# Re-pacing of the operand-form generator over the first heads, and the matching schedule of the first set's weight load and add

A Trainium2 kernel in Tile, reviewed for correctness before it was run.

## The reference

~~~python
import math
import jax, jax.numpy as jnp
from jax import lax
import numpy as np
D_MODEL = 2048
BATCH = 1
SEQ = 256
DEPTH = 1
N_HEADS = 16
QK_NOPE_DIM = 128
ROPE_DIM = 64
V_HEAD_DIM = 128
Q_LORA_RANK = 512
KV_LORA_RANK = 512
MLA_WIDTH = N_HEADS * V_HEAD_DIM
CONV_WIDTH = D_MODEL
CONV_K = 3
ROPE_THETA = 10000.0
RMS_EPS = 1e-6
BLOCK_Q = 128
IN_SPLIT = [
    Q_LORA_RANK,
    KV_LORA_RANK,
    ROPE_DIM,
    MLA_WIDTH,
    CONV_WIDTH,
    CONV_WIDTH,
    CONV_WIDTH,
    CONV_WIDTH,
    D_MODEL,
    D_MODEL,
]
IN_TOTAL = sum(IN_SPLIT)
kernel_name = "hybrid_mla_shortconv_gated_merge"
def _rmsnorm(x, g):
    xf = x.astype(jnp.float32)
    r = lax.rsqrt(jnp.mean(xf * xf, axis=-1, keepdims=True) + RMS_EPS)
    return (xf * r * g.astype(jnp.float32)).astype(x.dtype)
def _rope_tables(positions):
    inv_freq = ROPE_THETA ** (-jnp.arange(0, ROPE_DIM, 2, dtype=jnp.float32) / ROPE_DIM)
    ang = positions.astype(jnp.float32)[..., None] * inv_freq
    return jnp.cos(ang), jnp.sin(ang)
def _apply_rope(x, cos, sin):
    xf = x.astype(jnp.float32)
    x1, x2 = jnp.split(xf, 2, axis=-1)
    out = jnp.concatenate([x1 * cos - x2 * sin, x1 * sin + x2 * cos], axis=-1)
    return out.astype(x.dtype)
def _causal_mla_attention(q_nope, q_rope, k_nope, k_rope, v):
    b, s, h, _ = q_nope.shape
    nb = s // BLOCK_Q
    scale = 1.0 / math.sqrt(QK_NOPE_DIM + ROPE_DIM)
    qn_blocks = q_nope.reshape(b, nb, BLOCK_Q, h, QK_NOPE_DIM).transpose(1, 0, 2, 3, 4)
    qr_blocks = q_rope.reshape(b, nb, BLOCK_Q, h, ROPE_DIM).transpose(1, 0, 2, 3, 4)
    key_pos = jnp.arange(s, dtype=jnp.int32)
    def one_block(args):
        qn, qr, blk = args
        sc = (jnp.einsum('bqhd,bkhd->bhqk', qn, k_nope)
              + jnp.einsum('bqhr,bkr->bhqk', qr, k_rope)).astype(jnp.float32) * scale
        q_pos = blk * BLOCK_Q + jnp.arange(BLOCK_Q, dtype=jnp.int32)
        mask = key_pos[None, :] <= q_pos[:, None]
        sc = jnp.where(mask[None, None], sc, -jnp.inf)
        p = jax.nn.softmax(sc, axis=-1).astype(v.dtype)
        return jnp.einsum('bhqk,bkhd->bqhd', p, v)
    out = lax.map(one_block, (qn_blocks, qr_blocks, jnp.arange(nb, dtype=jnp.int32)))
    return out.transpose(1, 0, 2, 3, 4).reshape(b, s, h, V_HEAD_DIM)
def setup_inputs(seed: int = 0) -> dict:
    key = jax.random.key(seed)
    ks = jax.random.split(key, 16)
    f32 = jnp.float32
    def w(k, shape, fan_in):
        return jax.random.normal(k, shape, f32) * (fan_in ** -0.5)
    def gain(k, n):
        return 1.0 + 0.02 * jax.random.normal(k, (n,), f32)
    x = jax.random.normal(ks[0], (BATCH, SEQ, D_MODEL), f32)
    start = jax.random.randint(ks[1], (BATCH, 1), 0, 1024, dtype=jnp.int32)
    positions = start + jnp.arange(SEQ, dtype=jnp.int32)[None, :]
    return {
        "x": x,
        "positions": positions,
        "pre_norm_g": gain(ks[2], D_MODEL),
        "w_in": w(ks[3], (D_MODEL, IN_TOTAL), D_MODEL),
        "q_a_norm_g": gain(ks[4], Q_LORA_RANK),
        "w_q_b": w(ks[5], (Q_LORA_RANK, N_HEADS * (QK_NOPE_DIM + ROPE_DIM)), Q_LORA_RANK),
        "kv_a_norm_g": gain(ks[6], KV_LORA_RANK),
        "w_kv_b": w(ks[7], (KV_LORA_RANK, N_HEADS * (QK_NOPE_DIM + V_HEAD_DIM)), KV_LORA_RANK),
        "conv_w": w(ks[8], (CONV_K, CONV_WIDTH), CONV_K),
        "w_o_mla": w(ks[9], (MLA_WIDTH, D_MODEL), MLA_WIDTH),
        "w_o_conv": w(ks[10], (CONV_WIDTH, D_MODEL), CONV_WIDTH),
        "w_out": w(ks[11], (D_MODEL, D_MODEL), D_MODEL),
        "post_norm_g": gain(ks[12], D_MODEL),
    }
def reference(x, positions, pre_norm_g, w_in, q_a_norm_g, w_q_b, kv_a_norm_g, w_kv_b,
              conv_w, w_o_mla, w_o_conv, w_out, post_norm_g):
    b, s, _ = x.shape
    cos, sin = _rope_tables(positions)
    for _layer in range(DEPTH):
        h = _rmsnorm(x, pre_norm_g)
        proj = jnp.einsum('bsd,de->bse', h, w_in)
        cuts = [int(c) for c in np.cumsum(IN_SPLIT)[:-1]]
        (q_a, c_kv, k_rope, z_mla, c_in, b_gate, c_gate, z_conv,
         g_mla, g_conv) = jnp.split(proj, cuts, axis=-1)
        q = jnp.einsum('bsr,re->bse', _rmsnorm(q_a, q_a_norm_g), w_q_b)
        q = q.reshape(b, s, N_HEADS, QK_NOPE_DIM + ROPE_DIM)
        q_nope, q_rope = q[..., :QK_NOPE_DIM], q[..., QK_NOPE_DIM:]
        kv = jnp.einsum('bsr,re->bse', _rmsnorm(c_kv, kv_a_norm_g), w_kv_b)
        kv = kv.reshape(b, s, N_HEADS, QK_NOPE_DIM + V_HEAD_DIM)
        k_nope, v = kv[..., :QK_NOPE_DIM], kv[..., QK_NOPE_DIM:]
        q_rope = _apply_rope(q_rope, cos[:, :, None, :], sin[:, :, None, :])
        k_rope = _apply_rope(k_rope, cos, sin)
        attn = _causal_mla_attention(q_nope, q_rope, k_nope, k_rope, v)
        attn = attn.reshape(b, s, MLA_WIDTH) * jax.nn.silu(z_mla)
        y_mla = jnp.einsum('bse,ed->bsd', attn, w_o_mla)
        u = c_gate * c_in
        u_pad = jnp.pad(u, ((0, 0), (CONV_K - 1, 0), (0, 0)))
        conv = sum(conv_w[k] * u_pad[:, k:k + s] for k in range(CONV_K))
        y_conv = jnp.einsum('bse,ed->bsd', b_gate * conv * jax.nn.silu(z_conv), w_o_conv)
        merged = jax.nn.sigmoid(g_mla) * y_mla + jax.nn.sigmoid(g_conv) * y_conv
        out = jnp.einsum('bsd,de->bse', merged, w_out)
        x = x + _rmsnorm(out, post_norm_g)
    return x
_drawn_inputs = setup_inputs
def setup_inputs(seed=0):
    import zlib
    import numpy as np
    out = dict(_drawn_inputs(seed))
    spreads = {}
    factors = {'q_a_norm_g': 8.0, 'kv_a_norm_g': 8.0, 'post_norm_g': 4.103}
    for name, (base, spread) in spreads.items():
        noise = np.random.default_rng([zlib.crc32(name.encode()), seed]).standard_normal(out[name].shape)
        drawn = base * np.exp(spread * noise) if base else spread * noise
        out[name] = __import__('jax').numpy.asarray(drawn.astype(out[name].dtype))
    for name, factor in factors.items():
        out[name] = (out[name] * factor).astype(out[name].dtype)
    return out
~~~

## The kernel before

This version passed the check below.

Parts that the change does not touch are left out, as marked.

~~~python
import math
from contextlib import ExitStack
import numpy as np
import concourse.bass as bass
import concourse.tile as tile
from concourse import mybir
from concourse._compat import with_exitstack
from concourse.masks import make_causal_mask, make_identity
F32 = mybir.dt.float32
F32R = mybir.dt.float32r
I32 = mybir.dt.int32
AF = mybir.ActivationFunctionType
ALU = mybir.AluOpType
PSUM = bass.MemoryType.PSUM
P = 128
S = 256
NT = S // P
D = 2048
KD = D // P
H = 16
DN = 128
DR = 64
DV = 128
R = 512
KR = R // P
HG = 2
NG = H // HG
HV = 4
NV = H // HV
EPS = 1e-6
SCALE = 1.0 / math.sqrt(DN + DR)
MASKED = -3e38
LOWEST = -3.4e38
UNIT = 2048
LINE = 32
HALF = UNIT // 2
SQ = S // 4
XW = S + R
PV = {}
# ... lines 40 to 46 left out
PV_N = _at
# ... lines 48 to 61 left out
FINE = _parts_exact(9, 7)
COARSE = _parts_exact(16, 3)
_terms = [(2.0**29 * c, 0, c) for c in FINE] + [(2.0**14 * c, 1, c) for c in FINE]
TERMS = [(w, c) for m, w, c in sorted(_terms, reverse=True) if m > 2.0**-29]
@with_exitstack
def tile_layer(ctx: ExitStack, tc: tile.TileContext, xw, w0, xb, x, pos, pvec, post_g, wc, wz, wcv, wkr, wqk, wqr, wv, cwr, wsq, out):
# ... lines 68 to 70 left out
    const = ctx.enter_context(tc.tile_pool(name="const", bufs=1))
    top = ctx.enter_context(tc.tile_pool(name="top", bufs=1, side="right"))
    ssq = top.tile([P, NT, LINE // 2], F32, name="ssq")
    part = top.tile([P, LINE], F32, name="part")[:, :NT]
    row_s = [top.tile([P, LINE], F32, name=f"fss{t}")[:, :1] for t in range(NT)]
    row_r = [top.tile([P, LINE], F32, name=f"frr{t}")[:, :1] for t in range(NT)]
    ident = top.tile([P, P], F32, name="ident")
    top.tile([P, 184 - P], F32, name="top_pad")
    wpool = ctx.enter_context(tc.tile_pool(name="wpool", bufs=1))
    psum = ctx.enter_context(tc.tile_pool(name="psum", bufs=1, space=PSUM))
    dram = ctx.enter_context(tc.tile_pool(name="dram", bufs=1, space=bass.MemoryType.DRAM))
# ... lines 82 to 89 left out
    SETS = (1, 2, 3)
    set_unit, set_at = {}, {}
    SLOTS = (
# ... lines 93 to 103 left out
    for h in range(H):
# ... lines 105 to 108 left out
        head = [(h, i) for i in range(4)]
        if h // HV in SETS and h % HV == 1:
            head[2:2] = made[h]
        else:
            head[3:3] = made[h]
        order += (first if h == 0 else []) + head
    for i, j in order:
        if i == "z":
            u_gate[j // 4][j % 4] = add(wz[j // 4, j % 4])
        elif i in ("a", "r", "v"):
            u_grp[i, j] = add({"a": wqk, "r": wqr, "v": wv}[i][j], R if i == "r" else UNIT)
        elif i // 4 in SETS and i % 4 < 2:
            v = i // 4
            block = {"q": wcv[4 * v], "p": wcv[4 * v + 1]}
# ... lines 123 to 132 left out
    PART = (0, 2, 1, 3)
# ... lines 134 to 153 left out
    def load_raw(i):
# ... lines 155 to 158 left out
        if t is None:
            t = wpool.tile([P, UNIT], F32, name=f"raw{i}", tag="raw", bufs=3)
        if i == 0:
            pieces = [(S, XW, w0), (XW, 2 * XW, xb[0])]
        elif i in (1, 2):
            pieces = [(j * XW, (j + 1) * XW, xb[2 * i - 1 + j]) for j in range(2)]
        elif i in u_first:
            pieces = []
        else:
# ... lines 168 to 178 left out
    def split_unit(i):
# ... lines 180 to 184 left out
        if i == u_kr:
            t = t[:, :w].rearrange("p (k c) -> p k c", k=KD)
            for h in range(2):
                both = wpool.tile([P, HALF], F32R, name=f"whi{i}_{h}", tag="whi", bufs=5)
# ... lines 189 to 194 left out
        if i <= u_qa[-1]:
            hi, lo = (wpool.tile([P, HALF], F32R, name=f"{o}{i}", tag=o, bufs=5) for o in ("whi", "wlo"))
# ... lines 197 to 203 left out
        for h in range(0, w, HALF):
            n = min(HALF, w - h)
            if i == u_out[3, 2]:
                both = spool.tile([P, 2, HALF], F32R, name=f"whl{i}_{h}", tag=LAST[len(last_parts)], bufs=1)
                last_parts.append(both)
                hi, lo = both[:, 0, :], both[:, 1, :]
            else:
                hi = wpool.tile([P, HALF], F32R, name=f"whi{i}_{h}", tag="whi", bufs=5)
                lo = wpool.tile([P, HALF], F32R, name=f"wlo{i}_{h}", tag="wlo", bufs=5)
# ... lines 213 to 236 left out
    def bank(name, tag="mm", bufs=2):
        return psum.tile([P, 512], F32, name=name, tag=tag, bufs=bufs)
# ... lines 239 to 262 left out
    pv = const.tile([P, -(-PV_N // LINE) * LINE + S], F32, name="pv")
# ... lines 264 to 268 left out
    const.tile([P, P], F32, name="place")
    mhalf = const.tile([P, 1], F32, name="mhalf")
    nc.gpsimd.memset(mhalf[:, :], -0.5)
    hpi = const.tile([P, 1], F32, name="hpi")
    nc.gpsimd.memset(hpi[:, :], math.pi / 2)
    warm = const.tile([P, 1], F32, name="warm")
# ... lines 275 to 279 left out
    const.tile([P, LINE - 8 + 112 + P], F32, name="const_pad")
    r_x = const.tile([P, S], F32, name="r_x")
    r_both = const.tile([P, LINE], F32, name="r_both")
# ... lines 283 to 285 left out
    hp = main.enter_context(tc.tile_pool(name="hp", bufs=1, reuse_waits="tile"))
    def both_tile(n, i):
        return hp.tile([P, 4, 2 * S], F32R, name=f"{n}_both{i}", tag=f"both{i}", bufs=1)
# ... lines 289 to 296 left out
    fp = fstack.enter_context(tc.tile_pool(name="fp", bufs=1, side="right"))
    def at_tile(name, v, shape=(P, HALF), dt=F32):
        return fp.tile(list(shape), dt, name=name, tag=f"at{v}", bufs=1)
# ... lines 300 to 302 left out
    cv_f = fp.tile([P, KD // 2, S], F32, name="cv_f")
    def other_half(name, shape, dt):
        return fp.tile(shape, dt, name=name, tag="other", bufs=1)
    x_half = other_half("x_half", [P, UNIT], F32)
    bstack = ctx.enter_context(ExitStack())
    bp = bstack.enter_context(tc.tile_pool(name="bp", bufs=1, side="right"))
    estack = main.enter_context(ExitStack())
    early_pool = estack.enter_context(tc.tile_pool(name="early_pool", bufs=1))
    lstack = ctx.enter_context(ExitStack())
    lp = lstack.enter_context(tc.tile_pool(name="lp", bufs=1, side="right"))
    qa = lp.tile([P, KR, 2 * S], F32R, name="qa")
    ckv = lp.tile([P, KR, 2 * S], F32R, name="ckv")
    cos_t = bp.tile([P, S], F32, name="cos_t")
    sin_t = bp.tile([P, S], F32, name="sin_t")
    kr = bp.tile([P, 2, S], F32R, name="kr")
    mask = bp.tile([P, 3 * P], F32, name="mask")
# ... lines 319 to 324 left out
    room = early_pool.tile([P, 3 * HALF], F32, name="room")
    early[u_qa[3]], early[u_qa[4]] = x_tok[0][:, : 2 * XW], x_half[:, : 2 * XW]
    early[u_qa[5]] = room[:, : 2 * XW]
    def temp(name, shape=(P, S), dt=F32, bufs=2, tag=None):
        tag, n = tag or name.rstrip("0123456789_"), shape[-1]
        if n % LINE == 0:
            return bp.tile(list(shape), dt, name=name, tag=tag, bufs=bufs)
        return bp.tile([P, -(-n // LINE) * LINE], dt, name=name, tag=tag, bufs=bufs)[:, :n]
    def turned(src, via, n, far=None, queue=nc.gpsimd):
# ... lines 334 to 336 left out
        if far is None:
            far = dram.tile([P, P * n], F32, name="far", tag=f"far{n}", bufs=4)[:, :]
# ... lines 339 to 372 left out
    def input_norm():
# ... lines 374 to 381 left out
        far = dram.tile([NT, S // NT], F32, name="far_r")
# ... lines 383 to 466 left out
    def latent_norm(name, pss, then=None):
# ... lines 468 to 476 left out
        far = dram.tile([P, NT * R], F32, name=f"far_{name}")
# ... lines 478 to 545 left out
    def group_a(g, together=False):
# ... lines 547 to 549 left out
        q = narrow([f"qn{g}_{j}" for j in range(HG)], w, 0, qa, ({}, {}) if g else (cv2, cv2))
        in_set = h // 4 in SETS and h % 4 < 2
        kws = (cv2, cv2) if in_set else ({"tag": "y", "bufs": 1}, {"tag": "st", "bufs": 1})
        keys = lambda: narrow([f"kn{g}_{j}" for j in range(HG)], w, HG, ckv, kws)
# ... lines 554 to 608 left out
    def softmax(h, sc, wide_sc, behind):
# ... lines 610 to 627 left out
        def second():
            for t in range(NT):
# ... lines 630 to 633 left out
                )
                if h // HV in SETS and h % HV == 0:
                    tc.keep_in_program_order(now)
            nc.vector.reciprocal(rs[:, :], sm[:, :])
# ... lines 638 to 666 left out
    far_cv, far_m = (
        [dram.tile([P, NT * 512], F32, name=f"far_{n}{g}") for g in range(4)] for n in ("cv", "m")
# ... lines 669 to 695 left out
    def channels(h, i):
        if h // 4 in SETS and h % 4 < 2:
            for what, u in u_head[h][i]:
                set_step(h // 4, what, take(u))
# ... lines 700 to 738 left out
            set_part["3"] = at_tile(f"form3_{at}", at, (P, 4, 2, P), F32R)
        tc.keep_in_program_order(
            nc.sync.dma_start(
                out=form_slot(n).rearrange("p k j c -> p (k j c)").bitcast(F32), in_=far_form[n][:, : 8 * P]
            )
        )
    def split_sum(j, name):
        halves = set_s(j) if name == "V7" else [set_t[:, :HALF], set_t[:, HALF:]]
        parts = []
        for h, half in enumerate(halves):
            hi = wpool.tile([P, HALF], F32R, name=f"chi{j}_{name}_{h}", tag="whi", bufs=5)
            lo = wpool.tile([P, HALF], F32R, name=f"clo{j}_{name}_{h}", tag="wlo", bufs=5)
            split_act(hi[:, :], lo[:, :], half)
            parts.append((hi, lo))
        if name in ("V5", "V6"):
            set_add(set_t, wcv[4 * j + (name == "V6"), 1])
        return parts
    SET_BANK = {"X": ("x", 1), "Y": ("y", 1), "Z": ("cv", 2), "W": ("cv", 2)}
    def set_bank(j, b):
        if (j, b) not in set_ps:
            tag, bufs = SET_BANK[b]
            set_ps[j, b] = bank(f"set{j}_{b}", tag=tag, bufs=bufs)
        return set_ps[j, b]
    def set_product(j, f, b, w):
        first = (j, b) not in set_ps
        ps = set_bank(j, b)
        for k in range(4):
            if f in ("5", "3", "6", "7"):
                a = [form_slot(f)[:, k, i, :] for i in range(2)]
            else:
                i, t = {"11": (0, 0), "12": (1, 0), "22": (1, 1)}[f]
                a = [x_both[:, 4 * i + k, o + t * P : o + (t + 1) * P] for o in (0, S)]
            product(ps[:, :], a, w(k, 512), first and k == 0, k == 3, **({} if first else {"skip_group_check": True}))
    def set_copy(j, name, b, dst):
        set_res[j, name] = dst
        tc.keep_in_program_order(nc.scalar.activation(dst, set_ps[j, b][:, :], AF.Copy))
    def set_join(dst, a, b, op):
        nc.vector.tensor_tensor(dst, a, b, op=op)
    def set_step(j, what, w):
        if what == "Q1":
            set_product(j, "11", "X", w)
            set_copy(j, "a", "X", temp("cg", (P, 512), bufs=1)[:, :])
            set_form("7")
        elif what == "V5":
            set_product(j, "5", "Z", w)
            set_copy(j, "c", "Z", cv_t(j, 1))
        elif what == "V6":
            set_product(j, "6", "X", w)
            set_copy(j, "b", "X", cv_t(j, 0))
        elif what == "V3":
            set_product(j, "3", "Z", w)
        elif what == "V7":
            set_product(j, "7", "X", w)
            c = set_res[j, "c"]
            set_join(c, c, set_ps[j, "X"][:, :], ALU.subtract)
            set_join(c, set_ps[j, "W"][:, :], c, ALU.add)
        elif what == "Q2":
            set_product(j, "12", "Y", w)
        elif what == "V4":
            set_product(j, "22", "X", w)
        elif what[0] == "q":
            pss = [set_bank(j, "Z"), set_bank(j, "W")]
            quarter(pss, w, what[1], (None, 2), (1, 0) if what[1] == 2 else (0, 1), skip_group_check=True)
            if what[1] == 3:
                b = set_res[j, "b"]
                set_join(b, set_ps[j, "Z"][:, :], b, ALU.subtract)
        else:
            quarter([set_ps[j, "Y"], set_ps[j, "X"]], w, what[1], (None, None), skip_group_check=True)
            if what[1] == 3:
                a, b, c = (set_res[j, n] for n in "abc")
                nc.vector.scalar_tensor_tensor(c, set_ps[j, "X"][:, :], r_sq[:, 1:2], c, op0=ALU.mult, op1=ALU.mult)
                set_join(a, set_ps[j, "Y"][:, :], a, ALU.add)
                nc.vector.scalar_tensor_tensor(b, a, r_sq[:, 0:1], b, op0=ALU.mult, op1=ALU.mult)
    def channels_done(j, n):
        for t in range(NT):
            ps, r = cv_ps["now"][t], r_col[:, t : t + 1]
            w, u = cv_w[:, t, :], cv_t(j, t)
            if n == 0:
                nc.scalar.activation(u, ps[:, :], AF.Copy, scale=r)
            elif n == 1:
                nc.vector.scalar_tensor_tensor(u, ps[:, :], r, u, op0=ALU.mult, op1=ALU.mult)
            elif n == 2:
                nc.scalar.activation(w, ps[:, :], AF.Copy, scale=r)
            else:
                g = temp("cg", (P, 512), bufs=1)
                nc.scalar.activation(g[:, :], ps[:, :], AF.Silu, scale=r)
                nc.vector.tensor_tensor(w, w, g[:, :], op=ALU.mult)
    def channels_join(j, t):
        u, w = cv_t(j, t), cv_w[:, t, :]
        nc.vector.tensor_tensor(u, u, w, op=ALU.mult)
        via = temp("cw", (P, 512), bufs=2) if t else temp("mv2", (P, 512), bufs=1, tag="mv2x")
        go, _ = turned(u, via, 4, far_cv[j][:, 512 * t : 512 * (t + 1)])
        go()
        return lambda: None
    def taps(j, ts, tiles=None):
        def bring(dst, src):
            tc.keep_in_program_order(nc.gpsimd.dma_start(out=dst, in_=src))
        def tap(d):
            cw = temp("cw", (P, 512), bufs=2)
            bring(cw[:, :], cwr[2 - d : 3 - d, 512 * j : 512 * (j + 1)].to_broadcast([P, 512]))
            return cw
        def join(dst, a, b, op):
            tc.keep_in_program_order(nc.vector.tensor_tensor(dst, a, b, op=op))
        both = []
        for i, t in enumerate(ts):
            u, parts = cv_t(j, t), []
            for d in (1, 2):
                m = tiles and tiles[i]
                m = m[d - 1] if m else temp(f"mv{d}", (P, 512), bufs=1, tag=f"mv{d}x")
                if t:
                    bring(m[:d, :], cv_slots[P - d :, j % 2, 0, :])
                else:
                    tc.keep_in_program_order(nc.gpsimd.memset(m[:d, :], 0.0))
                bring(m[d:, :], u[: P - d, :])
                parts.append(m[:, :])
            both.append((u, parts))
        cws = [tap(d) for d in (1, 2)]
        yield
        for u, parts in both:
            for a, cw in zip(parts, cws):
                join(a, a, cw[:, :], ALU.mult)
            join(parts[0], parts[0], parts[1], ALU.add)
        cw = tap(0)
        yield
        for u, parts in both:
            join(u, u, cw[:, :], ALU.mult)
            join(u, u, parts[0], ALU.add)
        yield
    cv_w = bp.tile([P, NT, 512], F32, name="cv_w")
    KH = KD // 2
    FORMS = ("11", "5", "6", "7", "22", "3", "12")
    far_form = {n: dram.tile([P, KH * 2 * P], F32, name=f"far_form{n}") for n in FORMS}
    def make_forms():
        kq = 2
        keep = tc.keep_in_program_order
        area = room[:, :HALF].rearrange("p (i k s) -> p i k s", i=2, k=kq)
        sums_2 = [room[:, HALF + i * S : HALF + (i + 1) * S].rearrange("p (k c) -> p k c", k=kq) for i in range(2)]
        size = kq * 2 * P
        n_form = 0
        set_part["3"] = at_tile("form3_first", 3, (P, 4, 2, P), F32R)
        for c in range(KH // kq):
            for i in range(2):
                hi, lo = (
                    x_both.tiles[c // 2 * 2 + i][:, c % 2 * kq : c % 2 * kq + kq, o : o + S].bitcast(F32) for o in (0, S)
                )
                keep(nc.vector.tensor_tensor(area[:, i], hi, lo, op=ALU.add))
            yield
            a11, a21 = area[:, 0, :, :P], area[:, 0, :, P:]
            a12, a22 = area[:, 1, :, :P], area[:, 1, :, P:]
            v, w = (f[:, :, :] for f in sums_2)
            for n, o, a, b, op in (
                ("5", v, a21, a22, ALU.subtract), ("7", w, a11, a21, ALU.subtract),
                ("6", v, v, a11, ALU.subtract), ("3", w, a12, v, ALU.add),
            ):
                keep(nc.vector.tensor_tensor(o, a, b, op=op))
                if n != "7" and c < 4 // kq:
                    f = form_slot(n)[:, kq * c : kq * (c + 1)]
                    hi, lo = f[:, :, 0, :], f[:, :, 1, :]
                    f = f.bitcast(F32)
                else:
                    at = 3 * HALF // 2 + n_form % 3 * size
                    n_form += 1
                    f = room[:, at : at + size].rearrange("p (k j c) -> p k j c", k=kq, j=2)
                    hi, lo = f[:, :, 0, :].bitcast(F32R), f[:, :, 1, :].bitcast(F32R)
                keep(nc.scalar.activation(hi, o, AF.Copy))
                keep(nc.vector.tensor_tensor(lo, o, hi.bitcast(F32), op=ALU.subtract))
                yield
                to = far_form[n][:, c * size : (c + 1) * size].rearrange("p (k j c) -> p k j c", k=kq, j=2)
                keep(nc.scalar.dma_start(out=to, in_=f))
        while True:
            yield
    def copied_form(u, n):
        i, t = {"11": (0, 0), "12": (1, 0), "22": (1, 1)}[n]
        w = 4 * 2 * P
        part = x_both.tiles[2 * u + i][:, :, :].rearrange("p k (j t c) -> p t k j c", j=2, t=NT)[:, t]
        to = far_form[n][:, u * w : (u + 1) * w].rearrange("p (k j c) -> p k j c", k=4, j=2)
        tc.keep_in_program_order(nc.scalar.dma_start(out=to, in_=part.bitcast(F32)))
    form, sums = {}, {}
    def bring_form(n):
        tc.keep_in_program_order(
            nc.sync.dma_start(
                out=form[n][:, :, :, :].rearrange("p k j c -> p (k j c)").bitcast(F32), in_=far_form[n][:, :]
            )
        )
    form_steps = make_forms()
    tap, coming, ps_by_head = None, [], {}
    def arrive():
        coming.pop(0)()
    def score(h, later=False):
        made_here = scores(h)
        def start():
            second = made_here(bool(later))
            def end():
                ps_by_head[h], come = second()
                coming.append(come)
            return end
        def rest():
            start()()
        return start if later == "two" else rest if later else rest()
    def form_step(h, i):
        if h < 3:
            for _ in range((3, 2, 2)[i] if h < 3 else 1):
                next(form_steps)
        j = h // 4 + 1
        if h % 4 == 3 and j in SETS:
            if i == 0:
                set_load(j)
            elif i == 1:
                set_add_t(j)
            else:
                if j > SETS[0]:
                    set_form("5")
                if j == SETS[-1]:
                    set_form("3", 0)
    far_at = {v: dram.tile([P, HALF], F32, name=f"far_at{v}") for v in (0, 1)}
    m_raw = []
    def turned_unit(far, both, first, tag=None, queue=nc.sync):
        box = []
        def load():
            name = f"turned_{both.name}{first}"
            if tag:
                t = spool.tile([P, UNIT], F32, name=name, tag=tag, bufs=1)
            else:
                t = wpool.tile([P, UNIT], F32, name=name, tag="raw", bufs=3)
            for i, f in enumerate(far):
                tc.keep_in_program_order(queue.dma_start(out=t[:, i * 1024 : (i + 1) * 1024], in_=f[:, :]))
            box.append(t)
            if tag:
                m_raw.append(t)
        def split(i):
            def go(keep=False):
                for t in range(NT):
                    o = i * 1024 + t * 512
                    split_turned(box[0][:, o : o + 512], both[first + i], t, keep)
            return go
        return [[load if i == 0 else None, split(i), None, None] for i in range(len(far))]
    def split_turned(src, both, t, keep=False):
        ts, lo = slice(t * P, (t + 1) * P), slice(t * P + S, (t + 1) * P + S)
        split_act(quarters(both[:, :, ts]), quarters(both[:, :, lo]), by_rows(src, 4), keep)
    class Late(list):
        def __init__(self, name, make):
            list.__init__(self, [None] * 4)
            self.name, self.make = name, make
        def __getitem__(self, i):
            if list.__getitem__(self, i) is None:
                self[i] = self.make(i)
            return list.__getitem__(self, i)
    at_b, cv_b = (Late(n, lambda i, n=n: both_tile(n, i)) for n in ("at", "cv"))
    def split_branch(i):
        for t in range(NT):
            split_turned(at_t(i)[:, t, :], at_b[i], t, True)
    def at_home(i):
        at_now[i] = at_tile(f"at_back{i}", i)
        tc.keep_in_program_order(nc.sync.dma_start(out=at_now[i][:, :], in_=far_at[i][:, :]))
    cv_u = [u for a, b in ((0, 2), (2, 4)) for u in turned_unit(far_cv[a:b], cv_b, a)]
    for h in range(H):
        v, at = divmod(h, HV)
        if h == H - 2:
            estack.close()
            lstack.close()
            mstack = ctx.enter_context(ExitStack())
            fleft = main.enter_context(tc.tile_pool(name="fleft", bufs=1, reuse_waits="tile"))
            form["11"] = fleft.tile([P, KH, 2, P], F32R, name="form_11", tag="f11", bufs=1)
            for u in range(2):
                early[u_first[u]] = sums["rt", u] = fleft.tile([P, UNIT], F32, name=f"first_rt{u}", tag=f"rt{u}", bufs=1)
            mvp = mstack.enter_context(tc.tile_pool(name="mvp", bufs=1))
            tap = taps(3, (1, 0), [[mvp.tile([P, 512], F32, name=f"mv_{d}") for d in (1, 2)], None])
            next(tap)
        if at == 0:
            for i in range(4):
                gates(v, i)
                if v == 0 and i == 0:
                    ckv_come()
                elif v == 0 and i == 1:
                    key_rope()
                elif v == 0 and i == 2:
                    latent_split("qa", qa, "q_g")
                elif v and i == 0:
                    arrive()
                elif v and i == 1:
                    pt = turn(ps_by_head.pop(h - 1))
                elif v and i == 2:
                    o = values(h - 1, pt)
                    next(o)
                    finish_all(make("v", v))
                    scored = score(h, later="two")
                    finish_all(o)
                if v == 2 and i:
                    copied_form(1, ("11", "12", "22")[i - 1])
                if v in SETS and i == 0:
                    set_load_s(v)
                if v in SETS and i == 3:
                    set_add_s(v, 0)
            if not v:
                copied_form(0, "11")
                latent_split("ckv", ckv, "kv_g")
            gates_done(v)
            if v:
                scored = scored()
            if v in SETS:
                set_add_s(v, 1)
        if h == 0:
            ahead(u_grp["r", 0])
            for i, n in zip(first, ("12", "22", None)):
                finish_all(make(*i))
                if n:
                    copied_form(0, n)
        if h in (6, 10):
            tc.keep_in_program_order(nc.sync.dma_start(out=far_at[h // 4 - 1][:, :], in_=at_now[h // 4 - 1][:, :]))
        channels(h, 0)
        if h == H - 1:
            at_home(1)
        if at == 2:
            score(h)
        if v and at == 0:
            scored()
            arrive()
        form_step(h, 0)
        if h == H - 1:
            next(tap)
        if h == 0:
            score(h)
        if at in (1, 3) and h < H - 1:
            arrive()
        if at == 0:
            coming.append(gates_turn(v, 0))
        channels(h, 1)
        if at == 0:
            arrive()
            coming.append(gates_turn(v, 1))
        else:
            pt = turn(ps_by_head.pop(h - 1))
        if h == H - 1:
            split_branch(0)
        if h == H - 2:
            score(h + 1)
        if at == 2 or at == 3 and h < H - 1:
            next(tap)
        if at == 2:
            arrive()
        form_step(h, 1)
        steps = [make(*i, *([at == 3] if i[0] == "a" else [])) for i in made[h]]
        made_first = v in SETS and at == 1
        if made_first:
            for g in steps:
                next(g)
        channels(h, 2)
        form_step(h, 2)
        if h == H - 1:
            split_branch(1)
            bring_form("11")
        if at:
            steps.append(values(h - 1, pt))
        for g in steps[len(made[h]) if made_first else 0 :]:
            next(g)
        if not at:
            arrive()
            if v:
                coming.append(channels_join(v - 1, 0))
        ahead_by_one = at in (0, 2) and h < H - 2
        if ahead_by_one:
            rest = score(h + 1, later=True)
        finish_all(*(steps if made_first else steps[::-1]))
        if h == H - 1:
            pt = turn(ps_by_head.pop(h))
        channels(h, 3)
        if h == H - 2:
            at_home(0)
        if ahead_by_one:
            rest()
        if at > 1 and h < H - 2:
            next(tap)
        while len(coming) > ahead_by_one and h < H - 1:
            arrive()
        if h == H - 1:
            load_raw(done["raw"])
            split_unit(done["split"])
            done.update(raw=done["raw"] + 1, split=done["split"] + 1)
            finish_all(values(h, pt))
            split_branch(3)
        if at == 3:
            coming.append(channels_join(v, 1))
        if at in (1, 2) and h < H - 3:
            tap = taps(v, (2 - at,))
            next(tap)
    coming.append(channels_join(3, 0))
    while coming:
        arrive()
    mstack.close()
    bstack.close()
    fstack.close()
    right = ctx.enter_context(ExitStack())
    wides = right.enter_context(tc.tile_pool(name="wides", bufs=1, side="right", reuse_waits="tile"))
    spool = right.enter_context(tc.tile_pool(name="spool", bufs=1, side="right", reuse_waits="tile"))
    LAST = ("f5", "f6")
    last_parts = []
    def form_tile(pool, n):
        return pool.tile([P, KH, 2, P], F32R, name=f"form_{n}", tag=f"f{n}", bufs=1)
    def sum_tile(name, tag, u):
        pool = fleft if tag == "rt" else spool
        return pool.tile([P, UNIT], F32, name=name, tag=f"{tag}{u}", bufs=1)
    def first_sums(tag):
        for u in range(2):
            sums[tag, u] = sum_tile(f"first_{tag}{u}", tag, u)
    form["5"] = form_tile(spool, "5")
    first_sums("rb")
    for n in ("3", "12"):
        form[n] = form_tile(spool, n)
    first_sums("rc")
    for n in ("6", "7", "22"):
        form[n] = form_tile(spool, n)
    def wide(name, tag, bufs=1):
        return wides.tile([P, 512], F32, name=name, tag=tag, bufs=bufs)
    kept = {}
    def keep(key, t):
        kept[key] = dram.tile([P, 512], F32, name="kept_" + "_".join(map(str, key)))
# ... lines 1155 to 1229 left out
    def paired(i, n, c, combine):
# ... lines 1231 to 1239 left out
        def split(name, u, src, plus, then):
            def go():
# ... lines 1242 to 1248 left out
                for h in range(2):
                    hi = wpool.tile([P, HALF], F32R, name=f"shi{i}_{name}{u}_{h}", tag="whi", bufs=5)
                    lo = wpool.tile([P, HALF], F32R, name=f"slo{i}_{name}{u}_{h}", tag="wlo", bufs=5)
# ... lines 1252 to 1322 left out
    ORDER = ("Q1", "V5", "V6", "V7", "V3", "V4", "Q2")
# ... lines 1324 to 1331 left out
    M_TAGS = ("f7", "f3", "f22", "f12")
    m_b = Late("m", lambda i: spool.tile([P, 4, 2 * S], F32R, name=f"m_both{i}", tag=M_TAGS[i], bufs=1))
# ... lines 1334 to 1355 left out
    def last_fetches():
        area = spool.tile([P, UNIT], F32, name="m3_area", tag="f6", bufs=1)
# ... lines 1358 to 1371 left out
    AHEAD = 8
# ... lines 1373 to 1426 left out
    set_t = spool.tile([P, UNIT], F32, name="set_t", tag="rb0", bufs=1)
# ... lines 1428 to 1432 left out
    def split_set(name, src):
        parts = []
        for h in range(2):
            hi = wpool.tile([P, HALF], F32R, name=f"ohi_{name}_{h}", tag="whi", bufs=5)
            lo = wpool.tile([P, HALF], F32R, name=f"olo_{name}_{h}", tag="wlo", bufs=5)
# ... lines 1438 to 1453 left out
    def form_split(n, src):
        if n in ("5", "7"):
            set_forms["57"] = set_forms.get("57") or spool.tile([P, 2, 4, 2, P], F32R, name="m_form57", tag="rc1", bufs=1)
            f = set_forms["57"][:, "57".index(n)]
        else:
            set_forms["63"] = set_forms.get("63") or spool.tile([P, 2, 4, 2, P], F32R, name="m_form63", tag="rb1", bufs=1)
# ... lines 1460 to 1479 left out
    BANKS = {"X": ("st", 1), "Y": ("o", 1), "Z": ("cv", 2), "W": ("cv", 2)}
# ... lines 1481 to 1495 left out
    def out_block(c, t, ps):
        cs = slice(512 * c, 512 * c + 512)
        junk = op.tile([P, 512], F32, name=f"junk{c}_{t}", tag="junk", bufs=2)
# ... lines 1499 to 1522 left out
    def finish_by_two(t, ps):
# ... lines 1524 to 1528 left out
        dg = op.tile([P, P], F32, name="dg")
        tc.keep_in_program_order(nc.scalar.activation(dg[:, :], ident[:, :], AF.Copy, scale=rr[:, 0:1]))
        o = op.tile([P, 512], F32, name="o_fin")
# ... lines 1532 to 1620 left out
    for j, (_, mm, after) in enumerate(steps):
# ... lines 1622 to 1625 left out
        if j == 4:
            main.close()
            op = ctx.enter_context(tc.tile_pool(name="op", bufs=1))
            xr = op.tile([P, NT, D], F32, name="xr")
            og = op.tile([P, NT, D], F32, name="og")
            gb = op.tile([P, D], F32, name="gb")
            set_7 = op.tile([P, UNIT], F32, name="set_7")
# ... lines 1633 to 1644 left out
def kernel(x, positions, pre_norm_g, w_in, q_a_norm_g, w_q_b, kv_a_norm_g, w_kv_b,
# ... lines 1646 to 1667 left out
    cols = {
        "pre_g": _feat(arr(pre_norm_g)), "q_g": _feat(arr(q_a_norm_g)), "kv_g": _feat(arr(kv_a_norm_g)),
        "freq": np.tile(freq, 4)[:, None],
# ... lines 1671 to 1701 left out
    for name, a in arrays.items():
        ins[f"{name}_dram"] = a
        args.append(
            nc.dram_tensor(f"{name}_dram", a.shape, mybir.dt.from_np(a.dtype), kind="ExternalInput").ap()
        )
    args.append(nc.dram_tensor("out_dram", (S, D), F32, kind="ExternalOutput").ap())
# ... lines 1708 to 1712 left out
~~~

## The change

The combined and split activation forms that `make_forms` builds are currently finished during heads 0 to 2, in uneven groups of three, two and two steps. The change spreads the same work over heads 0 to 3, with two steps per slot and then one, so that Vector and Scalar work is more even beside the matmuls. Because the generator now runs into head 3, the load and add that prepare the first set move to the last slot of that head. The later sets keep their places.

~~~diff
--- before.py
+++ after.py
@@ -935,18 +935,19 @@
         def rest():
             start()()
         return start if later == "two" else rest if later else rest()
     def form_step(h, i):
-        if h < 3:
-            for _ in range((3, 2, 2)[i] if h < 3 else 1):
+        if h < 4:
+            for _ in range(2 if h < 3 else 1):
                 next(form_steps)
         j = h // 4 + 1
         if h % 4 == 3 and j in SETS:
-            if i == 0:
+            late = j == SETS[0]
+            if i == 2 * late:
                 set_load(j)
-            elif i == 1:
+            if i == 1 + late:
                 set_add_t(j)
-            else:
+            if i == 2:
                 if j > SETS[0]:
                     set_form("5")
                 if j == SETS[-1]:
                     set_form("3", 0)
~~~

## The check

The check is the build for the chip, then a run in the instruction-level simulator with its race detector on. The run must end, and the outputs must be finite and agree with the reference within bounds. The ways it can end:

A. it passes
B. a data race: two accesses to the same memory (SBUF, PSUM or DRAM) that nothing orders, a PSUM bank conflict among them
C. a semaphore race: a wait that different increments can meet, or an increment or clear that is not ordered with a wait and can change what the wait sees
D. deadlock or hang: instructions wait on each other for ever, whether the build finds the cycle, the simulator stops, or the run times out
E. NaN or inf turns up in an output or on the way
F. wrong values: finite, but they differ from the reference by more than the check allows
G. a read of memory that was never written or still holds another tile's data, or an access out of bounds
H. the build refuses the kernel: no space, an operand or instruction that the hardware rules do not allow, or a check of the builder such as low-precision accumulation
I. the chip stops the program with an error

## The review, before the run

**Step count.** `KH // kq` is 8 // 2 = 4 trips. Each trip yields once after the two `area` sums and once in each of the four form steps, so there are 20 yields. Each form's DMA comes after its yield, so the last DMA (form "3", c = 3) needs a 21st `next`. Before: 3 heads × (3 + 2 + 2) = 21. After: 3 × (2 + 2 + 2) + 3 × 1 = 21. The 21st falls at h = 3, i = 2, and the generator then parks in `while True: yield`. No form is lost, and `StopIteration` cannot arise.

**Branch rewrite.** For h = 3, j = 1 and `late` is true. Slots 0 and 1 do nothing for the set. Slot 2 runs `set_load(1)`, then `set_add_t(1)`. For h = 7 and 11, `2 * late` is 0 and `1 + late` is 1, so load, add and the `set_form` calls stay at slots 0, 1 and 2. For h = 15, j = 4 is not in `SETS`.

**`room` reuse.** This is the place that deserves the least trust, because the bodies of `set_load` and `set_add_t` are not shown.
- `make_forms` fills all of `room`: `area` is 0–1023, `sums_2` is 1024–1535, and staging is 1536 plus three areas of 512, up to 3071.
- If `set_t` lies in `room`, a load at slot 0 would now be overwritten by the forms.
- In `form_step` the `next(form_steps)` loop comes first. The last form DMA is therefore traced before `set_load(1)`, and both touch a tracked tile, so the load waits for the reads.
- If `set_t` lies elsewhere, the delay is harmless.

**Load followed at once by add.** `set_add_t` is traced after `set_load` on the same destination, so it waits for the load's completion. The two are adjacent now, which can stall a queue but leaves no access unordered.

**Is set 1 ready in time?** Its steps belong to `h // 4 in SETS and h % 4 < 2`, hence heads 4 and 5. After form_step(3, 2) come `made[3]`, `channels(3, 3)`, the four `gates` of v = 1 and `make("v", 1)`, all before `channels(4, 0)`. With that much in between, `split_sum` should not be traced before the load. `set_load_s` and `set_add_s` already sit in head 4.

**Early consumers of the forms.**
- The resident halves of "5", "6" and "3" use c < 2 and are all written by the 10th `next`.
- The DMA of "7" at c = 1 is issued by the 9th; twelve calls are made by the end of head 1.
- `set_form("7")` reads `far_form[n][:, : 8 * P]`, which is 1024 columns, exactly c = 0 and 1 at 512 each.
- The c = 2 and 3 halves are only stored to DRAM here. The visible full reload, `bring_form`, starts at h = 15.

**Sources.** The generator reads `x_both.tiles[2]` and `[3]` in head 3. `copied_form(1, ...)` at v = 2 reads the same tiles later, so they are still live.

**Slots and deadlock.** The change adds no tile. `form3_first` on tag `at3` is still first written in head 0, at the 5th `next`. `early_pool` closes at h = 14. A load waiting for `room` depends only on form work that precedes it in the code, so it adds no wait backwards. The kept Vector, Scalar and DMA instructions still follow a producer-first order.

**PSUM and numerics.** No bank, accumulation flag or operand changes. The chain through `v` and `w` (5, 7, 6, 3) keeps its order. The staging rotation `n_form % 3` is the same sequence with its reuse tracked. The Trainium skill's DMA page (DMA: Bandwidth & Descriptors) asks for a completion wait between a DMA write and an accumulate on the same bytes; the tracked dependency supplies it.

**Remaining risk.** Hidden code could use `set_t` or `room` between slots 0 and 2 of head 3, or the scheduler could meet a slot conflict under the new order.

Chances: A 87%, B 2%, C 1%, D 3%, E 1%, F 3%, G 1%, H 2%, I 0%.

Forecast: A

## The result

The version passed the check.

## An earlier try

An earlier version of this change produced NaN or inf:

~~~text
NonfiniteError: far_form3_659 has 65536 nan elements, 25%
~~~

From that version to this one:

~~~diff
--- before.py
+++ after.py
@@ -931,19 +931,19 @@
             def end():
                 ps_by_head[h], come = second()
                 coming.append(come)
             return end
         def rest():
             start()()
         return start if later == "two" else rest if later else rest()
     def form_step(h, i):
         if h < 4:
-            for _ in range(2 if h < 3 else (1, 1, 0)[i]):
+            for _ in range(2 if h < 3 else 1):
                 next(form_steps)
         j = h // 4 + 1
         if h % 4 == 3 and j in SETS:
             late = j == SETS[0]
             if i == 2 * late:
                 set_load(j)
             if i == 1 + late:
                 set_add_t(j)
             if i == 2:
~~~

## Which parts matter

Each of these was run through the same check:

- the change without its part at lines 939 to 940 (from `if h < 3:`) of the kernel before: passed the check
- the change without its part at lines 944 to 948 (from `if i == 0:`) of the kernel before: gave wrong values ("output 0 (1, 256, 2048): relative error 1.370e-01 (under 2e-2 is asked for); farthest at (0, 110, 365): -4.200141906738281 for -0.48533332347869873")

## Why

**The step count.** `KH // kq` is 4. Each trip of `make_forms` yields once after its sums and once in each of four form steps, which makes 20 yields. Each form's store to `far_form` stands after its yield, so the store of form "3" in the last trip needs a 21st `next`.

The new pacing, `for _ in range(2 if h < 3 else 1):`, gives 18 calls in heads 0 to 2 and 3 in head 3, which is 21. The old 3, 2, 2 over three heads was also 21.

The earlier try decides this point. Its head 3 used `(1, 1, 0)[i]`, so 20 calls were made. `far_form["3"]` is 128 × 2048 elements, and one trip's store covers 128 × 512 = 65536, which is 25%. The tool reported `far_form3_659 has 65536 nan elements, 25%`. That matches one store that was never issued. One call too few breaks the change.

**The order of set 1 against the generator.** In head 3 the three calls are numbers 19, 20 and 21.
- Call 19 stores form "7" of the last trip and stages form "6".
- Call 20 stores "6", then computes and stages "3".
- Call 21 stores "3".

In the passing version slot 2 runs call 21, then `set_load(j)`, then `set_add_t(j)`. The `next(form_steps)` loop stands above both in `form_step`, so the generator has finished before set 1 is loaded.

The run without the second part put the load after call 19 and the add after call 20, and it gave wrong values, a relative error of 1.370e-01. The run without the first part has all 21 calls done by the end of head 2 with the load still late, and it passed. The load at slot 0 also passed in the kernel before, where the generator ended earlier. So the later load is harmless alone, and the slower pacing gave wrong values without it. By these runs, what clashes is set 1's load or add with the generator calls that then came after it, out of 20 and 21.

**Which memory clashes.** For the last trip, calls 20 and 21 use only `room` and the DRAM forms. Call 20 reads `a12` from `area` (0–1023) and `v` (1024–1279). It writes `w` (1280–1535) and stages "3" at `n_form % 3` = 9 % 3 = 0, columns 1536–2047. Form "6" waits for its store at 8 % 3 = 2, columns 2560–3071.

A 2048-column `set_t` placed anywhere inside the 3072 columns of `room` would meet some of these in both directions. The load would spoil data still to be used, and the forms would spoil loaded weights. Tracked dependencies follow the order in the code, so such an error appears as finite wrong values, which is what the run showed.

**The later sets.** For heads 7 and 11, `late` is false, and load, add and `set_form` keep slots 0, 1 and 2.

**What stays open.** The bodies of `set_load` and `set_add_t` and the place of set 1's buffer are left out, so the overlap with `room` is inferred. No run shows which bytes were damaged. No run shows whether the new pacing saves time.

## On a chip

The Trainium skill's page "DMA: Bandwidth & Descriptors" says an accumulating DMA must wait for the earlier DMA's semaphore on the same bytes. If `set_add_t` is such a DMA, its place directly behind `set_load` rests on that wait, and its body is left out. Nothing shown says whether the new pacing is faster on a chip.

## The review in hindsight

The forecast was right. Two steps decided it: "the last DMA (form "3", c = 3) needs a 21st `next`", which the earlier try with 20 calls bears out, and "If `set_t` lies in `room`, a load at slot 0 would now be overwritten by the forms", which fits the wrong values when the second part was left out. It also saw that the `next` loop stands before the load in slot 2.

One line is wrong, though harmless: "The generator reads `x_both.tiles[2]` and `[3]` in head 3." Those reads occur only in the sums step of a trip. The last trip's sums are call 16, and calls 13 to 18 belong to head 2, so the reads are over before head 3.

The overwriting was given in one direction only. Call 20 still needs `a12`, `v` and the staged "6", so an early load into `room` would also spoil the forms.

## What to carry to other kernels

When a generator's steps are spread differently, count the `next` calls against the yields plus any work after the last yield; here 20 calls lost one store and 21 were complete. Then find what was scheduled behind the generator's old end and check whether it shares memory with the generator and so must move behind the new end: the left-out run shows that here slowing the generator alone gives wrong values. A framework that orders accesses as the code writes them will carry out a wrong code order faithfully, so a clean race report does not vouch for it.
